# A change to a kernel

A Trainium2 kernel in Tile. Each change is traced through the code before it is run; then its result is given, and at the end why.

## The inputs

From the reference program:

~~~python
D_MODEL = 1024
BATCH = 1
SEQ = 2048
DEPTH = 1
D_MIX = 2 * D_MODEL
D_POOL = D_MIX // 2
D_MLSTM = D_MIX - D_POOL
POOL_WINDOWS = (2, 4, 8, 16)
N_POOL_GROUPS = len(POOL_WINDOWS)
POOL_GROUP_DIM = D_POOL // N_POOL_GROUPS
N_HEADS = 4
HEAD_DIM = D_MLSTM // N_HEADS
QKV_BLOCK = 4
N_QKV_BLOCKS = D_MLSTM // QKV_BLOCK
CONV_WIDTH = 5
CHUNK = 128
N_DIRS = 2
EPS = 1e-6
NEG_INF = -1e30
kernel_name = "hymba_pool_mlstm_bidir_block"
_drawn_inputs = setup_inputs
def setup_inputs(seed: int = 0) -> dict:
    key = jax.random.key(seed)
    ks = jax.random.split(key, 20)
    nrm = jax.random.normal
    f32 = jnp.float32
    x = nrm(ks[0], (BATCH, SEQ, D_MODEL), f32)
    norm_in_g = 1.0 + 0.1 * nrm(ks[1], (DEPTH, D_MODEL), f32)
    w_in = nrm(ks[2], (DEPTH, D_MODEL, 2 * D_MIX), f32) * D_MODEL ** -0.5
    pool_w = nrm(ks[3], (DEPTH, N_POOL_GROUPS, POOL_GROUP_DIM, POOL_GROUP_DIM), f32) * POOL_GROUP_DIM ** -0.5
    pool_scale = 1.0 + 0.1 * nrm(ks[4], (DEPTH, D_POOL), f32)
    conv_w = nrm(ks[5], (DEPTH, CONV_WIDTH, D_MLSTM), f32) * CONV_WIDTH ** -0.5
    conv_b = 0.01 * nrm(ks[6], (DEPTH, D_MLSTM), f32)
    w_q = nrm(ks[7], (DEPTH, N_QKV_BLOCKS, QKV_BLOCK, QKV_BLOCK), f32) * QKV_BLOCK ** -0.5
    w_k = nrm(ks[8], (DEPTH, N_QKV_BLOCKS, QKV_BLOCK, QKV_BLOCK), f32) * QKV_BLOCK ** -0.5
    w_v = nrm(ks[9], (DEPTH, N_QKV_BLOCKS, QKV_BLOCK, QKV_BLOCK), f32) * QKV_BLOCK ** -0.5
    w_gates = nrm(ks[10], (DEPTH, N_DIRS, 3 * D_MLSTM, 2 * N_HEADS), f32) * (3 * D_MLSTM) ** -0.5
    b_i = 0.1 * nrm(ks[11], (DEPTH, N_DIRS, N_HEADS), f32)
    b_f = jnp.linspace(3.0, 6.0, N_HEADS, dtype=f32) + 0.1 * nrm(ks[12], (DEPTH, N_DIRS, N_HEADS), f32)
    b_gates = jnp.concatenate([b_i, b_f], axis=-1)
    mh_norm_w = 1.0 + 0.1 * nrm(ks[13], (DEPTH, D_MLSTM), f32)
    skip_w = 1.0 + 0.1 * nrm(ks[14], (DEPTH, D_MLSTM), f32)
    w_out = nrm(ks[15], (DEPTH, D_MIX, D_MODEL), f32) * D_MIX ** -0.5
    norm_out_g = 1.0 + 0.1 * nrm(ks[16], (D_MODEL,), f32)
    return {"x": x, "norm_in_g": norm_in_g, "w_in": w_in, "pool_w": pool_w, "pool_scale": pool_scale,
            "conv_w": conv_w, "conv_b": conv_b, "w_q": w_q, "w_k": w_k, "w_v": w_v,
            "w_gates": w_gates, "b_gates": b_gates, "mh_norm_w": mh_norm_w, "skip_w": skip_w,
            "w_out": w_out, "norm_out_g": norm_out_g}
def setup_inputs(seed=0):
    import zlib
    import numpy as np
    out = dict(_drawn_inputs(seed))
    spreads = {}
    factors = {'conv_b': 4.176}
    for name, (base, spread) in spreads.items():
        noise = np.random.default_rng([zlib.crc32(name.encode()), seed]).standard_normal(out[name].shape)
        drawn = base * np.exp(spread * noise) if base else spread * noise
        out[name] = __import__('jax').numpy.asarray(drawn.astype(out[name].dtype))
    for name, factor in factors.items():
        out[name] = (out[name] * factor).astype(out[name].dtype)
    return out
~~~

## The kernel

This version passes the check below. Parts that the changes do not touch are left out, as marked.

~~~python
from contextlib import ExitStack
import numpy as np
import concourse.bass as bass
import concourse.tile as tile
from concourse import mybir
from concourse.masks import make_identity
from concourse._compat import with_exitstack
F32 = mybir.dt.float32
F32R = mybir.dt.float32r
AF = mybir.ActivationFunctionType
ALU = mybir.AluOpType
PSUM = bass.MemoryType.PSUM
DRAM = bass.MemoryType.DRAM
P = 128
S = 2048
D = 1024
KT = D // P
NB = 4
BT = S // NB
NH = 4
HD = 256
NC = S // P
E = HD + 2
# ... lines 24 to 27 left out
FIRST = 7 * P
HALO = S // 2 - FIRST + 2
def edge_factors():
    cols = []
    spans = []
    for w in WINDOWS:
        left = (w - 1) // 2
        right = w - 1 - left
# ... lines 36 to 42 left out
def hymba_block(ctx, tc, xT, x, w_in, wpxT, pool_w, bqT, bkT, bvT, bv, w_g, b_g, par, edge, w_out, g_out, out):
    nc = tc.nc
    def open_pool(stack, name, bufs=1, side="left", **kw):
        return stack.enter_context(tc.tile_pool(name=name, bufs=bufs, side=side, reuse_waits="tile", **kw))
    cpool = open_pool(ctx, "cpool")
    dram = ctx.enter_context(tc.tile_pool(name="dram", bufs=1, space=DRAM))
# ... lines 49 to 53 left out
    sz_s = dram.tile([8, P, S], F32, name="sz_s")
# ... lines 55 to 66 left out
    par_sb = cpool.tile([P, 8, 10], F32, name="par_sb")
# ... lines 68 to 72 left out
    ob = open_pool(ctx, "ob", bufs=4)
    pga = ExitStack()
    gap = open_pool(pga, "gap")
    gacc = gap.tile([P, NC, 16], F32, name="gacc")
    bg = gap.tile([P, 16], F32, name="bg")
    def split(src, hi, lo, lo_eng, hi_eng=None):
        if hi_eng is None:
            nc.scalar.copy(hi, src)
        else:
            hi_eng.tensor_copy(hi, src)
        lo_eng.tensor_tensor(lo, src, hi.bitcast(F32), op=ALU.subtract)
    PRODUCTS = ("P1", "P5", "P6", "P2", "P7", "P3", "P4")
    keep = ExitStack()
    kp = open_pool(keep, "kp")
# ... lines 87 to 91 left out
    ap = open_pool(ph1, "ap", side="right")
    psp = open_pool(ph1, "psp", side="right", space=PSUM)
    bstack = {k: ExitStack() for k in reversed(PRODUCTS)}
    bpool = {k: open_pool(stack, f"b{k}", side="right") for k, stack in bstack.items()}
    B, A, raw, sums = {}, {}, {}, {}
    ordered = []
    def pe(ins):
        return tc.keep_in_program_order(ins) if ordered else ins
    def load_raw(u):
# ... lines 101 to 107 stand in the diff
        a11, a12, a21, a22 = w1[:, :4], w1[:, 4:], w2[:, :4], w2[:, 4:]
        x, y, op_ = {"P5": lambda: (a21, a22, ALU.add), "P6": lambda: (sums["P5"], a11, ALU.subtract),
# ... lines 110 to 136 stand in the diff
        if k in ("P1", "P5", "P6"):
            pending.append(lambda: snap(k, ps))
        elif k == "P4":
            pending.append(lambda: put(1, 0, ps, None))
        else:
# ... lines 142 to 149 stand in the diff
            xs[t, kt] = pool.tile([P, BT], F32, name=f"x{t}{kt}")
            nc.sync.dma_start(out=xs[t, kt], in_=xT[2 * p + t][:, kt, :])
    def squares(t, kt):
        sq = ob.tile([P, BT], F32, name="op")
        nc.scalar.activation(sq, xs[t, kt], AF.Square)
        if kt == 0:
            rn[t] = xq[t].tile([P, BT], F32, name=f"rn{t}")
# ... lines 157 to 159 left out
    def norm_sums(pool, t):
        ss = psg.tile([P, 512], F32, name="pg")
        for i in range(4):
            nc.tensor.matmul(ss[:, i:i + 1], lhsT=rn[t][:, i * P:(i + 1) * P], rhs=ones[:, 0:1], start=True, stop=True)
        rs[t] = pool.tile([P, 4], F32, name=f"rs{t}")
        nc.vector.tensor_scalar(rs[t], ss[:, 0:4], 1.0 / D, EPS, op0=ALU.mult, op1=ALU.add)
        nc.gpsimd.tensor_tensor(rs[t], rs[t], mhalf, op=ALU.pow)
    def norm_spread(t):
        rb = psg.tile([P, BT], F32, name="pg")
        for i in range(4):
            nc.tensor.matmul(rb[:, i * P:(i + 1) * P], lhsT=rs[t][:, i:i + 1].to_broadcast([P, P]), rhs=ident,
                             start=True, stop=True)
        nc.scalar.copy(rn[t], rb)
# ... lines 173 to 227 stand in the diff
    def load_maps(p, i):
        mv = mvs[i] = hwp.tile([P, 2, 16 + P], F32, name="mv", bufs=4)
        if p:
# ... lines 231 to 233 left out
        for name, src in (("k", bkT), ("v", bvT)):
            t[name] = hwp.tile([P, P], F32, name=f"bl{name}")
            nc.sync.dma_start(out=t[name], in_=src[i])
        wq = t["q"] = hwp.tile([P, P + 48], F32, name="blq")
# ... lines 238 to 240 left out
    def make_maps(i):
        mv, t = mvs[i], small.pop(i)
# ... lines 243 to 246 left out
        nc.tensor.matmul(pg[:, P + 16:P + 32], lhsT=t["v"], rhs=wq[:, P + 32:], start=True, stop=True)
        nc.scalar.copy(mv[:, 0, :16], pg[:, P:P + 16])
        nc.scalar.mul(mv[:, 0, 16:], pg[:, :P], HD ** -0.5)
        nc.scalar.copy(mv[:, 1, :16], pg[:, P + 16:P + 32])
        nc.sync.dma_start(out=mv_s[i], in_=mv)
    def new_mx(p, i):
        mx = mxs[i] = mxp.tile([P, (HALO if p else 2) + S // 2 + (2 if p else 0)], F32, name="mx", bufs=3)
        if p:
            nc.sync.dma_start(out=mx[:, :HALO], in_=mt_s[i])
            nc.gpsimd.memset(mx[:, HALO + S // 2:], 0.0)
        else:
# ... lines 258 to 268 stand in the diff
    def conv_silu(p, i, a, n):
        c, m = cs[i, a], n * P
        nc.scalar.activation(c[:, :m], c[:, :m], AF.Silu, bias=par_sb[:, i, 5:6])
        nc.sync.dma_start(out=cT_s[i][:, a:a + m], in_=c[:, :m])
    def headwise(p, i, a, n, v):
        h, half, j = i // 2, i % 2, a // P
        src, off, dst = (mxs[i], at(p, a), v_s) if v else (cs.pop((i, a)), 0, kk_s)
        w = P + 2 if v and half else P
        st = sp.tile([P, 4, 16 + P + 2], F32, name="tokst", bufs=3)
        if w > P:
            nc.gpsimd.memset(st[:, :, 16 + P:17 + P], 1.0)
            nc.gpsimd.memset(st[:, :, 17 + P:], 0.0)
        for e2 in range(0, n, 2):
            m = min(2, n - e2)
            ps = psk.tile([P, 2, 16 + P], F32, name="hw")
            for e in range(m):
                o = off + (e2 + e) * P
                nc.tensor.matmul(ps[:, e, :], lhsT=src[:, o:o + P], rhs=mvs[i][:, v], start=True, stop=True)
            nc.scalar.copy(st[:, e2:e2 + m, :16 + P], ps[:, :m])
        gb = gacc[:, j:j + n, :]
        nc.gpsimd.tensor_tensor(gb, gb, st[:, :n, :16], op=ALU.add)
        nc.sync.dma_start(out=dst[h][:, j:j + n, half * P:half * P + w], in_=st[:, :n, 16:16 + w])
        if not v:
            toks[i, a] = st
    def keys_across(p, i, a, n):
        kk = toks.pop((i, a))
        ps = psk.tile([P, BT], F32, name="hw")
        for e in range(n):
            nc.tensor.transpose(ps[:, e * P:(e + 1) * P], kk[:, e, 16:16 + P], ident)
        kkT = sp.tile([P, BT], F32, name="kkTb", bufs=2)
        nc.scalar.copy(kkT[:, :n * P], ps[:, :n * P])
        nc.sync.dma_start(out=kkT_s[i][:, a:a + n * P], in_=kkT[:, :n * P])
    CHUNKS = (((0, 4), (4 * P, 3)), tuple((FIRST + 3 * n * P, 3) for n in range(3)))
    def put_mx(p, u):
        def put(e, t, ps, other):
            i = 2 * u[1] + e
# ... lines 305 to 307 left out
            a = at(p, p * S // 2 + t * BT)
            dst = mxs[i][:, a:a + BT]
            if other is None:
                nc.scalar.copy(dst, ps)
            else:
                nc.vector.tensor_tensor(dst, ps, other, op=ALU.add)
            if p == 0 and t == 1:
                nc.sync.dma_start(out=mt_s[i], in_=mxs[i][:, FIRST:])
        made = set()
        return put
    def put_z(p, u):
        def put(e, t, ps, other):
# ... lines 320 to 336 stand in the diff
                nc.gpsimd.memset(ux[:, W16 + S // 2:], 0.0)
                nc.gpsimd.tensor_copy(sz[:, :W8], szt[:, i])
            else:
                nc.gpsimd.memset(ux[:, W8:W16], 0.0)
        def put(e, t, ps, other):
            if not got:
                begin()
            ux, sz = got
            if e == 0:
# ... lines 346 to 354 stand in the diff
        i = u[1]
        g = i // 2
        win = WINDOWS[g]
        left = (win - 1) // 2
        if p == 0:
            nc.gpsimd.tensor_copy(uxt[:, i], ux[:, S // 2:S // 2 + W16])
            nc.gpsimd.tensor_copy(szt[:, i], sz[:, S // 2:S // 2 + W8])
        n_out = S // 2 + (W8 if p else -W8)
        xv = ux[:, :n_out + 2 * W8] if p else ux[:, W8:W8 + n_out + 2 * W8]
        sv = sz[:, :n_out] if p else sz[:, W8:W8 + n_out]
        tot, span, n = xv, n_out + 2 * W8, 1
# ... lines 366 to 372 stand in the diff
        o = W8 - left
        e0, nl, e1, nr = SPANS[g]
        if p:
            nc.vector.tensor_tensor(tot[:, o + n_out - nr:o + n_out], tot[:, o + n_out - nr:o + n_out],
                                    ed[:, e1:e1 + nr], op=ALU.mult)
        elif nl:
            nc.vector.tensor_tensor(tot[:, o:o + nl], tot[:, o:o + nl], ed[:, e0:e0 + nl], op=ALU.mult)
        nc.vector.scalar_tensor_tensor(xv[:, W8:W8 + n_out], in0=tot[:, o:o + n_out], scalar=1.0 / win,
                                       in1=xv[:, W8:W8 + n_out], op0=ALU.mult, op1=ALU.subtract)
        yield
        nc.vector.scalar_tensor_tensor(sv, in0=xv[:, W8:W8 + n_out], scalar=par_sb[:, i, 6:7], in1=sv,
                                       op0=ALU.mult, op1=ALU.mult)
        a = S // 2 - W8 if p else 0
        nc.sync.dma_start(out=yp_s[i][:, a:a + n_out], in_=sv)
    def gate_rows(gp):
# ... lines 388 to 397 left out
        nc.vector.scalar_tensor_tensor(e, in0=fx2, scalar=-1.0, in1=fx2, op0=ALU.mult, op1=ALU.max)
        nc.scalar.activation(e, e, AF.Exp, scale=-1.0)
# ... lines 400 to 402 left out
        nc.vector.tensor_tensor(z, z, e, op=ALU.mult)
        z2 = gp.tile([P, P], F32, name="z2")
        nc.vector.tensor_tensor(z2, z, z, op=ALU.mult)
        yield
        acc = gp.tile([P, P], F32, name="acc")
        nc.vector.tensor_scalar(acc, z2, 1.0 / 17, 1.0 / 15, op0=ALU.mult, op1=ALU.add)
# ... lines 409 to 414 stand in the diff
        lf = gp.tile([P, NC, 8], F32, name="lf")
        nc.vector.scalar_tensor_tensor(lf.rearrange("p a b -> p (a b)"), in0=acc, scalar=-2.0, in1=fx2,
                                       op0=ALU.mult, op1=ALU.add)
        yield
        lfr = gp.tile([P, 2, NC, 4], F32, name="lfr")
        lir = gp.tile([P, 2, NC, 4], F32, name="lir")
        nc.vector.tensor_copy(lfr[:, 0], lf[:, :, 0:4])
        nc.vector.tensor_copy(lir[:, 0], gacc[:, :, 0:4])
# ... lines 423 to 429 stand in the diff
        pb = psg.tile([P, 512], F32, name="pg")
        nc.tensor.matmul(pb[:, :64], lhsT=le, rhs=lfr2[:, :64], start=True, stop=True)
        nc.tensor.matmul(pb[:, 64:P], lhsT=ge, rhs=lfr2[:, 64:], start=True, stop=True)
        b_tok = gp.tile([P, P], F32, name="b_tok")
        nc.vector.tensor_copy(b_tok, pb[:, :P])
        nc.vector.tensor_tensor(a_tok, lir2, b_tok, op=ALU.subtract)
        yield
# ... lines 437 to 441 left out
        for n in (1, 2, 4, 8, 16, 32, 64):
            g2 = gp.tile([P, P], F32, name="g2", bufs=2)
            nc.vector.tensor_copy(g2, gT)
# ... lines 445 to 450 stand in the diff
        yield
        pr = psg.tile([P, 512], F32, name="pg")
        nc.tensor.matmul(pr[:, 0:1], lhsT=lfr2, rhs=ones[:, 0:1], start=True, stop=True)
# ... lines 454 to 456 left out
        yield
# ... lines 458 to 461 left out
        yield
        mrow = gp.tile([1, 2, NC + 1, 4], F32, name="mrow")
        nc.vector.memset(mrow, 0.0)
        la4 = rows[:, 0].rearrange("p (d s h) -> p d s h", d=2, s=NC)
        ll4 = rows[:, 1].rearrange("p (d s h) -> p d s h", d=2, s=NC)
        glr = gp.tile([1, 2, NC, 4], F32, name="glr")
# ... lines 468 to 473 stand in the diff
        decr = gp.tile([1, 2, NC, 4], F32, name="decr")
        nc.vector.tensor_tensor(decr, mpr, glr, op=ALU.subtract)
        flat = lambda t: t.rearrange("p a b c -> p (a b c)")
        nc.scalar.activation(flat(decr), flat(decr), AF.Exp)
        yield
# ... lines 479 to 485 left out
        yield
        ngl = gp.tile([P, 1], F32, name="ngl")
        nc.vector.tensor_scalar(ngl, mg[:, 1:2], -1.0, None, op0=ALU.mult)
# ... lines 489 to 492 left out
        nc.scalar.activation(wr, gm, AF.Exp, scale=-1.0, bias=mg[:, 0:1])
# ... lines 494 to 496 left out
        yield
# ... lines 498 to 501 left out
        nc.scalar.activation(em_tok, em_tok, AF.Exp, scale=-1.0)
        nc.vector.tensor_copy(ws_tok, pr[:, 2 * P:3 * P])
    events = {}
    def at_slot(g, where, what, *args):
        events.setdefault((g, where), []).append(lambda: what(*args))
    def run_events(g, where):
# ... lines 508 to 547 stand in the diff
    def fold_steps(n):
        for _ in range(n):
            next(folds, None)
    def start_gates():
        nonlocal psg
        pmp.close()
        left["g"] = ExitStack()
        gates["pool"] = open_pool(left["g"], "gp")
        psg = open_pool(left["g"], "psq", bufs=2, space=PSUM)
        gates["rows"] = gate_rows(gates["pool"])
    def gate_step():
        if "rows" in gates and next(gates["rows"], "end") == "end":
# ... lines 560 to 667 stand in the diff
    pga.close()
    cbp = open_pool(ctx, "cbp", bufs=16)
    wst = open_pool(ctx, "wst", bufs=3)
    psu = open_pool(ctx, "psu", space=PSUM)
# ... lines 672 to 681 stand in the diff
        t["kw"] = t["pool"].tile([P, HD], F32, name="kw")
        nc.scalar.activation(t["kw"], t["k"], AF.Copy, scale=ws_tok[:, t["r"]:t["r"] + 1])
    def update(t, prev, pool, name, bufs):
        ps = psu.tile([P, 2, 512], F32, name="upd")
        for m in range(2):
            ms = slice(m * P, (m + 1) * P)
            pe(nc.tensor.matmul(ps[:, m, :E], lhsT=t["kw"][:, ms], rhs=t["v"], start=True, stop=True))
        new = pool.tile([P, 2, E], F32, name=name, bufs=bufs)
        if prev is None:
            nc.vector.tensor_copy(new, ps[:, :, :E])
        else:
            r = t["r"]
            nc.vector.scalar_tensor_tensor(new, in0=prev, scalar=dec_bc[:, r:r + 1], in1=ps[:, :, :E],
                                           op0=ALU.mult, op1=ALU.add)
        return new
    cb, bkv = {}, {}
    def backward(h, j):
        cb[h, j - 1] = update(bkv.pop((h, j)), cb.get((h, j)), cbp, "cb", 16)
    op = go = None
# ... lines 701 to 712 stand in the diff
            backward(*f)
            if firsts and firsts[0] in bkv:
                weigh_keys(bkv[firsts[0]])
    weights, wo, chores = {}, {}, []
    def load_out(half, n, queue=nc.sync):
        staged = []
        def load(kt):
            k0 = half * D + kt * P
            staged.append(wst.tile([P, 512], F32, name="wost"))
            queue.dma_start(out=staged[-1], in_=w_out[k0:k0 + P, n * 512:(n + 1) * 512])
        def parts(kt):
            hi = wo[n].tile([P, 512], F32R, name=f"woh{kt}{n}")
            lo = wo[n].tile([P, 512], F32R, name=f"wol{kt}{n}")
            split(staged[kt], hi, lo, nc.vector)
            weights[half, n].append((hi, lo))
        weights[half, n] = []
        for i in range(10):
            if i < 8:
                chores.append(lambda kt=i: load(kt))
            if i > 1:
                chores.append(lambda kt=i - 2: parts(kt))
    ys = {}
    def load_y(half, j):
        js = slice(j * P, (j + 1) * P)
        y = yp.tile([P, 8, P], F32, name="y", bufs=1)
# ... lines 738 to 740 left out
        def part(k):
            ks = slice(k * 2, k * 2 + 2)
# ... lines 743 to 748 left out
    def out_product(y, half, n, o, nxt, last):
        yh, yl = finish_y(y)
        ps = pso.tile([P, 512], F32, name="po")
        for kt in range(8):
            while len(weights[half, n]) <= kt:
                chores.pop(0)()
            hi, lo = weights[half, n][kt]
# ... lines 756 to 770 left out
    def fillers():
        first = [(0, 0), (0, 1), (1, 0), (1, 1)]
        tiles = [(n, j) for j in range(2, NC - 2) for n in range(2)]
        last = [(n, j + NC - 2) for n, j in first]
        pooled = [(0, *p) for p in first + tiles + last]
        pieces = pooled + [(1, *p) for p in first + [(n, j) for j in range(2, NC) for n in range(2)]]
# ... lines 777 to 782 left out
        for i, (half, n, j) in enumerate(pieces):
# ... lines 784 to 790 left out
            nxt = keys[i + 1:i + (3 if keys[i + 1:i + 2] == keys[i:i + 1] else 2)]
# ... lines 792 to 819 left out
        for _ in range(n):
            if not next(parcels, None):
                break
    held = {}
    def load_step(h, j):
# ... lines 825 to 828 left out
                held[name] = fp.tile([P, 2, 2 * P], F32, name=name, bufs=2 if name == "kkT" else 3)
                nc.sync.dma_start(out=held[name], in_=src[hs, :, ts].rearrange("a p t -> p a t"))
        tj = slice((j % 2) * P, (j % 2 + 1) * P)
        kkT, cT, sz = (held[name][:, :, tj] for name in ("kkT", "cT", "sz"))
# ... lines 833 to 856 left out
            pe(nc.tensor.matmul(sT[:, :P], lhsT=a["kkT"][:, m, :], rhs=a["cT"][:, m, :], start=(m == 0),
                                stop=(m == 1)))
# ... lines 859 to 912 left out
        a["py"] = pss.tile([P, 2, P], F32, name="py")
        for m in range(2):
            pe(nc.tensor.transpose(a["py"][:, m, :], a["hh"][:, m * P:(m + 1) * P], ident))
# ... lines 916 to 927 left out
        eng.tensor_tensor(yt, yt, a["sz"], op=ALU.mult)
# ... lines 929 to 935 left out
    live = {}
    def get(s):
        return live.get(s) if 0 <= s < steps else None
    def behind(s):
        h, j = divmod(s, NC)
        return (h + 1, NC - j) if 0 <= h and h + 1 < NH and j else None
    ordered.append(True)
    yp = fp = None
    def room(k):
        nonlocal yp, fp
        if k == 1:
            wo[0] = open_pool(ctx, "wo0")
            load_out(0, 0, nc.scalar)
        elif k == 3:
            yp = open_pool(ctx, "yp", bufs=2)
            ys[0, 0] = load_y(0, 0)
        elif k == 5:
            fp = open_pool(ctx, "fp", bufs=3)
            live[0] = load_step(0, 0)
            live[1] = load_step(0, 1)
        for _ in range(6):
            if chores:
                chores.pop(0)()
# ... lines 959 to 976 stand in the diff
    ph1.close()
    tp = open_pool(ctx, "tp", bufs=2)
    wo[1] = open_pool(ctx, "wo1")
    pb = ExitStack()
    bp = open_pool(pb, "bp", bufs=2, side="right")
    psn = open_pool(ctx, "psn", space=PSUM)
    pss = open_pool(ctx, "pss", space=PSUM)
    V, G = nc.vector, nc.gpsimd
    order = (
        ("store", 3, V), ("denominators_2", 1), ("ratio_0", 1),
# ... lines 987 to 990 left out
        ("exponentials", -1), ("weigh", -2, G), ("normalise_0", 1), ("weigh_scores", -1), ("fill_rest", 0),
# ... lines 992 to 994 left out
    pieces = dict(
# ... lines 996 to 998 left out
        transposes=transpose_step, join=join, store=store_step)
    for n, piece in (("denominators", denominators), ("moments", moments), ("normalise", normalise)):
        pieces.update({f"{n}_{k}": lambda t, *e, k=k, piece=piece: piece(t, k, *e) for k in range(4)})
    backs = dict(back_keys=weigh_keys)
    def run(span):
# ... lines 1004 to 1068 left out
def kernel(**inputs):
# ... lines 1070 to 1072 left out
    arrays, args = {}, []
    for name, a in _layout(**{k: np.asarray(v) for k, v in inputs.items()}).items():
        a = np.ascontiguousarray(a)
        arrays[f"in_{name}"] = a
        args.append(nc.dram_tensor(f"in_{name}", a.shape, mybir.dt.from_np(a.dtype), kind="ExternalInput").ap())
# ... lines 1078 to 1082 left out
~~~

## The check

Each version is built for the chip and then run in the instruction-level simulator with its race detector on. The run must end, and the outputs must be finite and agree with the reference within bounds. A version can fail by a data race, a semaphore race, a deadlock, NaN or inf, wrong values, a read of memory that it has not written, or a refusal by the build. The simulator fills memory that was never written with NaN and refuses most reads of bytes that still belong to an earlier tile. Tile gives a tile its slot at its first write; tiles of one tag take their slots in the order in which the code first writes them, while other ready work may be reordered; a deadlock over slots is found when the kernel is built.

## Change 1, to the kernel above

~~~diff
--- before.py
+++ after.py
@@ -101,7 +101,7 @@
         kind, i = u
         n = {"m": 16, "z": 24}.get(kind)
         for e, t in enumerate((wp_s[i], w_in[8 + i]) if n is None else (w_in[n + 2 * i], w_in[n + 1 + 2 * i])):
-            raw[u, e] = ap.tile([P, KT, P], F32, name=f"w{e}")
+            raw[u, e] = ap.tile([P, KT, P], F32, name=f"w{e}", bufs=2)
             nc.sync.dma_start(out=raw[u, e], in_=t)
     def sum_a(u, k):
         w1, w2 = raw[u, 0], raw[u, 1]
@@ -110,27 +110,32 @@
                      "P7": lambda: (a11, a21, ALU.subtract), "P3": lambda: (a12, sums["P6"], ALU.subtract)}[k]()
         sums[k] = ap.tile([P, 4, P], F32, name="sum", bufs=3)
         nc.gpsimd.tensor_tensor(sums[k], x, y, op=op_)
-    def prepare_a(u, k):
+    def high_a(u, k):
         v = {"P1": raw[u, 0][:, :4], "P2": raw[u, 0][:, 4:], "P4": raw[u, 1][:, 4:]}
-        hi = ap.tile([P, 4, P], F32R, name=f"ah{k}")
-        lo = ap.tile([P, 4, P], F32R, name=f"al{k}")
-        split(v[k] if k in v else sums[k], hi, lo, nc.vector)
-        A[k] = (hi, lo)
-    banks, snaps, pending = {}, {}, []
+        v = v[k] if k in v else sums[k]
+        hi = ap.tile([P, 4, P], F32R, name="ah", bufs=4)
+        nc.scalar.copy(hi, v)
+        A[u, k] = (hi, v)
+    def low_a(u, k):
+        hi, v = A[u, k]
+        lo = ap.tile([P, 4, P], F32R, name="al", bufs=4)
+        nc.vector.tensor_tensor(lo, v, hi.bitcast(F32), op=ALU.subtract)
+        A[u, k] = (hi, lo)
+    banks, snaps, pending, late = {}, {}, [], []
     def snap(name, ps):
         snaps[name] = ap.tile([P, BT], F32, name=name)
         nc.scalar.copy(snaps[name], ps)
-    def product(k, put, middle):
+    def product(u, k, put, between):
         if k == "P1":
             banks["y"] = psp.tile([P, BT], F32, name="psy", bufs=2)
         bank = "x" if k == "P2" else "z" if k in ("P5", "P3") else "y"
         if k in ("P5", "P2"):
             banks[bank] = psp.tile([P, BT], F32, name=f"ps{bank}")
         ps, first = banks[bank], k in ("P1", "P5", "P2")
-        (ah, al), (bh, bl) = A.pop(k), B[k]
+        (ah, al), (bh, bl) = A.pop((u, k)), B[k]
         for q in range(4):
-            if q == 2:
-                middle()
+            if q:
+                between(q)
             for n, (l, r) in enumerate(((ah, bh), (ah, bl), (al, bh))):
                 pe(nc.tensor.matmul(ps, lhsT=l[:, q, :], rhs=r[:, q, :], start=(first and q == 0 and n == 0),
                                     stop=(q == 3 and n == 2), skip_group_check=not first))
@@ -142,8 +147,12 @@
             e, t, other = {"P2": (0, 0, "P1"), "P7": (1, 1, "P5"), "P3": (0, 1, "P6")}[k]
             pending.append(lambda: put(e, t, ps, snaps[other]))
     def read_banks():
+        last = late[:]
+        late.clear()
         while pending:
             pending.pop(0)()
+        for what in last:
+            what()
     xs, rn, rs, xq = {}, {}, {}, {}
     def load_x(pool, p, t):
         for kt in range(KT):
@@ -173,55 +182,68 @@
     def scale_x(t, kt):
         nc.vector.scalar_tensor_tensor(xs[t, kt], in0=xs[t, kt], scalar=par_sb[:, kt, 9:10], in1=rn[t], op0=ALU.mult,
                                        op1=ALU.mult)
-    def prepare_b(k):
+    def block(k, q):
+        return xs[{"P7": 1, "P3": 1}.get(k, 0), q + (4 if k in ("P2", "P3", "P4") else 0)]
+    def sum_b(k, eng):
+        for q in range(4):
+            x11, x12, x21, x22 = xs[0, q], xs[1, q], xs[0, 4 + q], xs[1, 4 + q]
+            x, y = {"P5": (x12, x11), "P6": (x22, x11), "P7": (x22, x12), "P4": (x21, x11)}[k]
+            eng.tensor_tensor(block(k, q), x, y, op=ALU.subtract)
+    def high_b(k):
         hi = bpool[k].tile([P, 4, BT], F32R, name=f"bh{k}")
         lo = bpool[k].tile([P, 4, BT], F32R, name=f"bl{k}")
         for q in range(4):
-            x11, x12, x21, x22 = xs[0, q], xs[1, q], xs[0, 4 + q], xs[1, 4 + q]
-            v = {"P1": x11, "P5": x11, "P6": x11, "P2": x21, "P7": x12, "P3": x22, "P4": x21}[k]
-            if k in ("P5", "P6", "P7", "P4"):
-                x, y = {"P5": (x12, x11), "P6": (x22, x11), "P7": (x22, x12), "P4": (x21, x11)}[k]
-                (nc.vector if k in ("P5", "P6") else nc.gpsimd).tensor_tensor(v, x, y, op=ALU.subtract)
-            split(v, hi[:, q], lo[:, q], nc.vector)
+            nc.scalar.copy(hi[:, q], block(k, q))
         B[k] = (hi, lo)
-    plan = [("m", i) for i in range(4)] + [("z", 0)] + [("p", i) for i in range(8)] + [("z", i) for i in range(1, 4)]
+    def low_b(k):
+        hi, lo = B[k]
+        for q in range(4):
+            nc.vector.tensor_tensor(lo[:, q], block(k, q), hi[:, q].bitcast(F32), op=ALU.subtract)
+    plan = [("m", 0), ("z", 0), ("m", 1), ("z", 1), ("m", 2), ("m", 3), *(("p", i) for i in range(8)), ("z", 2), ("z", 3)]
     pmp = ExitStack()
     psk = open_pool(pmp, "psk", bufs=3, space=PSUM)
     psg = open_pool(pmp, "psg", space=PSUM)
-    def fold(g):
-        pwh = fop.tile([P, 2, HD], F32R, name="pwh")
-        pwl = fop.tile([P, 2, HD], F32R, name="pwl")
-        for ct in range(2):
-            pw = fop.tile([P, HD], F32, name="wt", bufs=3)
-            nc.sync.dma_start(out=pw, in_=pool_w[g][:, ct, :])
-            split(pw, pwh[:, ct, :], pwl[:, ct, :], nc.gpsimd)
-        wts = {}
-        def load(kt):
-            wts[kt] = fop.tile([P, 2, P], F32, name="wt", bufs=3)
-            nc.sync.dma_start(out=wts[kt], in_=wpxT[g][:, :, kt * P:(kt + 1) * P])
-        def parts(kt):
-            wh = fop.tile([P, 2, P], F32R, name="wh", bufs=2)
+    def fold():
+        pws, wts, whs, pss_ = {}, {}, {}, {}
+        pieces = [(g, kt) for g in range(4) for kt in range(KT)]
+        def load(g, kt):
+            if kt == 0:
+                pw = fop.tile([P, 2, HD], F32, name="pw")
+                nc.sync.dma_start(out=pw, in_=pool_w[g])
+                pws[g] = pw
+            wts[g, kt] = fop.tile([P, 2, P], F32, name="wt", bufs=4)
+            nc.sync.dma_start(out=wts[g, kt], in_=wpxT[g][:, :, kt * P:(kt + 1) * P])
+        def high(g, kt):
+            wh = fop.tile([P, 2, P], F32R, name="wh", bufs=3)
             wl = fop.tile([P, 2, P], F32R, name="wlf", bufs=2)
-            split(wts.pop(kt), wh, wl, nc.gpsimd)
-            return wh, wl
-        load(0)
-        load(1)
-        nxt = parts(0)
-        yield
-        for kt in range(KT):
-            wh, wl = nxt
-            if kt + 2 < KT:
-                load(kt + 2)
-            if kt + 1 < KT:
-                nxt = parts(kt + 1)
-            ps = psk.tile([P, 2, P], F32, name="hw")
+            nc.scalar.copy(wh, wts[g, kt])
+            whs[g, kt] = wh, wl
+            if kt == 0:
+                pwh = fop.tile([P, 2, HD], F32R, name="pwh")
+                pwl = fop.tile([P, 2, HD], F32R, name="pwl")
+                pws[g] = pws[g], pwh, pwl
+        def low(g, kt):
+            wh, wl = whs[g, kt]
+            nc.gpsimd.tensor_tensor(wl, wts.pop((g, kt)), wh.bitcast(F32), op=ALU.subtract)
+            if kt == 0:
+                pw, pwh, pwl = pws[g]
+                split(pw, pwh, pwl, nc.gpsimd)
+        def multiply(g, kt):
+            wh, wl = whs.pop((g, kt))
+            _, pwh, pwl = pws[g]
+            ps = pss_[g, kt] = psk.tile([P, 2, P], F32, name="hw")
             for ct in range(2):
                 for n, (l, r) in enumerate(((wh, pwh), (wh, pwl), (wl, pwh))):
                     nc.tensor.matmul(ps, lhsT=l[:, ct, :], rhs=r[:, ct, :], start=(ct == 0 and n == 0),
                                      stop=(ct == 1 and n == 2))
+        def store(g, kt):
             st = fop.tile([P, 2, P], F32, name="st")
-            nc.scalar.copy(st, ps)
+            nc.scalar.copy(st, pss_.pop((g, kt)))
             nc.scalar.dma_start(out=wp_s[2 * g:2 * g + 2, :, kt, :].rearrange("c p n -> p c n"), in_=st)
+        for t in range(-3, len(pieces) + 1):
+            for lag, what in ((-3, load), (1, store), (0, multiply), (-1, low), (-2, high)):
+                if 0 <= t - lag < len(pieces):
+                    what(*pieces[t - lag])
             yield
     mvs, mxs, cs, small, toks = {}, {}, {}, {}, {}
     mxp = sp = hwp = zp = None
@@ -258,11 +280,12 @@
             nc.gpsimd.memset(mx[:, :2], 0.0)
     def at(p, t):
         return t - FIRST + 2 if p else t + 2
+    def conv_first(p, i, a, n):
+        m, o = n * P, at(p, a) - 2
+        c = cs[i, a] = sp.tile([P, 4 * P], F32, name="c", bufs=3)
+        nc.scalar.activation(c[:, :m], mxs[i][:, o:o + m], AF.Copy, scale=par_sb[:, i, 0:1])
     def conv(p, i, a, n):
-        mx, m = mxs[i], n * P
-        c = cs[i, a] = sp.tile([P, 4 * P], F32, name="c", bufs=3)
-        o = at(p, a) - 2
-        nc.vector.tensor_scalar(c[:, :m], mx[:, o:o + m], par_sb[:, i, 0:1], None, op0=ALU.mult)
+        mx, m, c, o = mxs[i], n * P, cs[i, a], at(p, a) - 2
         for t in range(1, 5):
             nc.vector.scalar_tensor_tensor(c[:, :m], in0=mx[:, o + t:o + t + m], scalar=par_sb[:, i, t:t + 1],
                                            in1=c[:, :m], op0=ALU.mult, op1=ALU.add)
@@ -320,17 +343,19 @@
             sz = ob.tile([P, BT], F32, name="op")
             if other is not None:
                 nc.vector.tensor_tensor(sz, ps, other, op=ALU.add)
-            nc.scalar.activation(sz, ps if other is None else sz, AF.Silu)
             a = p * S // 2 + t * BT
-            nc.scalar.dma_start(out=sz_s[2 * u[1] + e][:, a:a + BT], in_=sz)
+            def rest():
+                nc.scalar.activation(sz, ps if other is None else sz, AF.Silu)
+                nc.sync.dma_start(out=sz_s[2 * u[1] + e][:, a:a + BT], in_=sz)
+            rest() if other is None else late.append(rest)
         return put
     W16, W8 = 16, 8
     def put_p(p, u):
         i = u[1]
         got = []
         def begin():
-            ux = zp.tile([P, W16 + S // 2 + W8], F32, name="ux")
-            sz = zp.tile([P, W8 + S // 2], F32, name="sz")
+            ux = zp.tile([P, W16 + S // 2 + W8], F32, name="ux", bufs=1)
+            sz = zp.tile([P, W8 + S // 2], F32, name="sz", bufs=1)
             got.extend((ux, sz))
             if p:
                 nc.gpsimd.tensor_copy(ux[:, :W16], uxt[:, i])
@@ -346,9 +371,11 @@
                 nc.vector.tensor_tensor(ux[:, W16 + t * BT:W16 + (t + 1) * BT], ps, other, op=ALU.add)
             else:
                 dst = sz[:, W8 + t * BT:W8 + (t + 1) * BT]
-                if other is not None:
+                if other is None:
+                    nc.scalar.activation(dst, ps, AF.Silu)
+                else:
                     nc.vector.tensor_tensor(dst, ps, other, op=ALU.add)
-                nc.scalar.activation(dst, ps if other is None else dst, AF.Silu)
+                    late.append(lambda: nc.scalar.activation(dst, dst, AF.Silu))
         return put, got
     def pool(p, u, got):
         ux, sz = got
@@ -366,7 +393,7 @@
         while n < win:
             span -= n
             nxt = zp.tile([P, S // 2 + 3 * W8], F32, name="win")
-            (nc.gpsimd if n < 4 else nc.vector).tensor_tensor(nxt[:, :span], tot[:, :span], tot[:, n:n + span],
+            (nc.gpsimd if n < (2, 4, 2, 2)[g] else nc.vector).tensor_tensor(nxt[:, :span], tot[:, :span], tot[:, n:n + span],
                                                               op=ALU.add)
             tot, n = nxt, 2 * n
             yield
@@ -409,6 +436,8 @@
         for n in (13, 11, 9, 7, 5, 3, 1):
             nc.vector.tensor_tensor(acc, acc, z2, op=ALU.mult)
             nc.vector.tensor_scalar(acc, acc, 1.0 / n, None, op0=ALU.add)
+            if n == 7:
+                yield
         yield
         nc.vector.tensor_tensor(acc, acc, z, op=ALU.mult)
         nc.vector.tensor_scalar(fx2, fx2, 0.0, None, op0=ALU.min)
@@ -423,7 +452,8 @@
         for j in range(NC):
             nc.vector.tensor_copy(lfr[:, 1, NC - 1 - j, :], lf[:, j, 4:8])
             nc.gpsimd.tensor_copy(lir[:, 1, NC - 1 - j, :], gacc[:, j, 4:8])
-        yield
+            if j % 5 == 4:
+                yield
         lfr2 = lfr.rearrange("p a b c -> p (a b c)")
         lir2 = lir.rearrange("p a b c -> p (a b c)")
         yield
@@ -445,6 +475,8 @@
             nc.vector.tensor_tensor(g2[:64, n:], gT[:64, n:], gT[:64, :P - n], op=ALU.max)
             nc.vector.tensor_tensor(g2[64:, :P - n], gT[64:, :P - n], gT[64:, n:], op=ALU.max)
             gT = g2
+            if n in (2, 16):
+                yield
         yield
         la = gp.tile([P, 1], F32, name="la")
         nc.vector.reduce_max(la, aT, axis=mybir.AxisListType.X)
@@ -468,6 +500,8 @@
         for s in range(NC):
             nc.vector.tensor_tensor(glr[:, :, s, :], mrow[:, :, s, :], la4[:, :, s, :], op=ALU.max)
             nc.vector.tensor_tensor(mrow[:, :, s + 1, :], glr[:, :, s, :], ll4[:, :, s, :], op=ALU.add)
+            if s % 6 == 5:
+                yield
         yield
         mpr = gp.tile([1, 2, NC, 4], F32, name="mpr")
         nc.vector.tensor_copy(mpr, mrow[:, :, :NC, :])
@@ -508,40 +542,47 @@
         for e in events.pop((g, where), ()):
             e()
     SLOTS, UNITS = len(PRODUCTS), len(plan)
-    SUMS = {3: "P5", 4: "P6", 5: "P7", 6: "P3"}
-    NEXT = {3: ("P1",), 4: ("P5",), 5: ("P6", "P2"), 6: ("P7",)}
-    OWN = {0: "P3", 1: "P4"}
+    LAST = 10
     puts = {}
+    def order(U):
+        return ("P1", "P2", "P5", "P6", "P7", "P3", "P4") if U == 0 else PRODUCTS
+    def weights_of(g, what, *ks):
+        U, k = divmod(g, SLOTS)
+        if U < 2 * UNITS:
+            k = order(U)[k]
+            if not ks or k in ks:
+                what(plan[U % UNITS], k)
+    def begin_a(g):
+        weights_of(g, sum_a, "P5", "P6", "P7", "P3")
     def slot(g):
         U, k = divmod(g, SLOTS)
         p, n = divmod(U, UNITS)
-        u, nxt = plan[n], plan[(n + 1) % UNITS] if U + 1 < 2 * UNITS else None
+        u = plan[n]
         run_events(g, "top")
         if k == 0:
             puts[U] = (put_mx if u[0] == "m" else put_z)(p, u) if u[0] != "p" else pooled[p, n][0]
+        if k == 5 and U + 2 < 2 * UNITS:
+            load_raw(plan[(n + 2) % UNITS])
+        begin_a(g + 4)
         read_banks()
-        if k in OWN:
-            prepare_a(u, OWN[k])
-        if nxt and k == 1:
-            load_raw(nxt)
-        if nxt and k in SUMS:
-            sum_a(nxt, SUMS[k])
-            for x in NEXT[k]:
-                prepare_a(nxt, x)
+        weights_of(g + 2, low_a)
+        weights_of(g + 3, high_a)
         run_events(g, "pre")
-        product(PRODUCTS[k], puts[U], lambda: run_events(g, "mid"))
+        product(u, order(U)[k], puts[U], lambda q: run_events(g, q))
+        if U == 0 and order(U)[k] == "P2":
+            events.setdefault((4, "pre"), []).insert(0, pending.pop())
         run_events(g, "end")
     left = {}
     def open_m(p):
         nonlocal mxp, sp, hwp
         pm = left["m"] = ExitStack()
-        hwp = open_pool(pm, "hwp", bufs=2, side="right")
+        hwp = open_pool(pm, "hwp", bufs=2)
         mxp = open_pool(pm, "mxp")
         sp = open_pool(pm, "sp")
     def open_z():
         nonlocal zp
         left["z"] = ExitStack()
-        zp = open_pool(left["z"], "pp", bufs=2)
+        zp = open_pool(left["z"], "pp", bufs=2, side="right")
     def open_x(t):
         left["x", t] = ExitStack()
         xq[t] = open_pool(left["x", t], f"xq{t}")
@@ -560,108 +601,120 @@
             del gates["rows"]
             left["g"].close()
     gates, pooled = {}, {}
+    BEGIN = (tuple(7 + 7 * n // 2 for n in range(16)), tuple(7 + 7 * n // 3 for n in range(24)))
     for p in range(2):
         G = p * UNITS * SLOTS
-        for n in range(4):
-            g = G + (n + 1) * SLOTS
-            chunks = [(i, *c) for i in (2 * n, 2 * n + 1) for c in CHUNKS[p]]
-            for s, c in zip(range(6) if p else (0, 1, 3, 5), chunks):
-                at_slot(g + s, "pre", conv, p, *c)
-                at_slot(g + s + 1, "pre", conv_silu, p, *c)
-                at_slot(g + s + 2, "mid", headwise, p, *c, 0)
-                at_slot(g + s + 2, "end", headwise, p, *c, 1)
-                at_slot(g + s + 3, "mid", keys_across, p, *c)
+        ms = [n for n, u in enumerate(plan) if u[0] == "m"]
+        chunks = [(i, *c) for i in range(8) for c in CHUNKS[p]]
+        for s, c in zip(BEGIN[p], chunks):
+            at_slot(G + s, "pre", conv_first, p, *c)
+            at_slot(G + s + 1, "pre", conv, p, *c)
+            at_slot(G + s + 2, "pre", conv_silu, p, *c)
+            at_slot(G + s + 3, 2, headwise, p, *c, 0)
+            at_slot(G + s + 4, 2, headwise, p, *c, 1)
+            at_slot(G + s + 5, 2, keys_across, p, *c)
+        for n, unit in enumerate(ms):
             for e in range(2):
-                at_slot(g - SLOTS + 4 + e, "pre", load_maps, p, 2 * n + e)
+                at_slot(G + unit * SLOTS + 4 + e, "pre", load_maps, p, 2 * n + e)
                 if p == 0:
-                    at_slot(g - 1 + e, "end", make_maps, 2 * n + e)
+                    at_slot(G + unit * SLOTS + 6 + e, "end", make_maps, 2 * n + e)
         at_slot(G + 4, "top", open_m, p)
-        g = G + 5 * SLOTS + 2
+        g = G + BEGIN[p][-1] + 7
         at_slot(g, "top", lambda: left["m"].close())
         if p == 0:
-            at_slot(g, "top", lambda: fos.close())
             at_slot(g, "top", open_x, 0)
-        at_slot(g, "top", open_z)
-        if p:
+        else:
             at_slot(g, "top", start_gates)
-            for s in range(24):
+            for s in range(27):
                 at_slot(g + s, "end", gate_step)
-        for n in range(5, 13):
-            pooled[p, n] = put_p(p, plan[n])
-            steps_ = pool(p, plan[n], pooled[p, n][1])
-            for s in range(6):
-                at_slot(G + (n + 1) * SLOTS + s, "pre", next, steps_, None)
+        at_slot(G + 6 * SLOTS + 4, "top", open_z)
+        for n, u in enumerate(plan):
+            if u[0] == "p":
+                pooled[p, n] = put_p(p, u)
+                steps_ = pool(p, u, pooled[p, n][1])
+                for s, calls in enumerate(((1, 0, 1, 1), (2, 0, 1, 1), (1, 1, 2, 1), (1, 1, 2, 2))[u[1] // 2]):
+                    for _ in range(calls):
+                        at_slot(G + (n + 1) * SLOTS + s, "pre", next, steps_, None)
         if p == 0:
-            at_slot(G + 13 * SLOTS + 6, "top", lambda: left["z"].close())
+            at_slot(G + 14 * SLOTS + 4, "top", lambda: left["z"].close())
     E0 = UNITS * SLOTS
     at_slot(E0 - 42, "pre", lambda: load_x(xq[0], 1, 0))
+    at_slot(E0 - 20, "top", open_x, 1)
+    at_slot(E0 - 20, "pre", lambda: load_x(xq[1], 1, 1))
     for kt in range(KT):
-        at_slot(E0 - 35 + kt // 2, "pre", squares, 0, kt)
-        at_slot(E0 - 30 + kt // 2, "pre", scale_x, 0, kt)
-        at_slot(E0 - 12 + kt // 2, "pre", squares, 1, kt)
-        at_slot(E0 - 7 + kt // 4, "pre", scale_x, 1, kt)
-    at_slot(E0 - 31, "mid", lambda: norm_sums(xq[0], 0))
-    at_slot(E0 - 31, "end", norm_spread, 0)
-    at_slot(E0 - 15, "top", open_x, 1)
-    at_slot(E0 - 15, "pre", lambda: load_x(xq[1], 1, 1))
-    at_slot(E0 - 9, "end", lambda: norm_sums(xq[1], 1))
-    at_slot(E0 - 8, "end", norm_spread, 1)
-    for k, s in zip(PRODUCTS, (1, 3, 4, 5, 7, 9, 10)):
-        at_slot(E0 - 7 + s, "pre", prepare_b, k)
+        at_slot(E0 - 38 + kt, "pre", squares, 0, kt)
+        at_slot(E0 - 28 + kt, "pre", scale_x, 0, kt)
+        at_slot(E0 - 16 + kt // 2, "pre", squares, 1, kt)
+        at_slot(E0 - 10 + kt // 2, "pre", scale_x, 1, kt)
+    at_slot(E0 - 30, 2, lambda: norm_sums(xq[0], 0))
+    at_slot(E0 - 30, "end", norm_spread, 0)
+    at_slot(E0 - 12, 2, lambda: norm_sums(xq[1], 1))
+    at_slot(E0 - 12, "end", norm_spread, 1)
+    V, G = nc.vector, nc.gpsimd
+    for s, what, *args in ((-6, high_b, "P1"), (-5, low_b, "P1"), (-5, sum_b, "P5", V), (-4, high_b, "P5"),
+                           (-3, low_b, "P5"), (-3, sum_b, "P6", V), (-2, high_b, "P6"), (-1, low_b, "P6"),
+                           (-2, sum_b, "P7", G), (-1, high_b, "P2"), (0, low_b, "P2"), (0, high_b, "P7"),
+                           (1, low_b, "P7"), (1, sum_b, "P4", G), (1, high_b, "P3"), (2, low_b, "P3"),
+                           (2, high_b, "P4"), (3, low_b, "P4")):
+        at_slot(E0 + s, "pre", what, *args)
     def close_x():
         left["x", 1].close()
         left["x", 0].close()
     events[E0 + 4, "top"].insert(0, close_x)
     events[4, "top"].insert(0, close_x)
     fos = ExitStack()
-    fop = open_pool(fos, "fop")
-    folds = (None for g in range(4) for _ in fold(g))
-    for s in range(6):
-        at_slot(s, "end", fold_steps, 2)
-    for s in (7, 8, 12, 13, 14, 15, 19, 20):
-        at_slot(s, "end", fold_steps, 2)
+    fop = open_pool(fos, "fop", side="right")
+    folds = fold()
+    events[4, "top"].insert(0, lambda: (fold_steps(40), fos.close()))
     warm = psg.tile([P, 512], F32, name="pg")
     for i in range(11):
         nc.tensor.matmul(warm[:, :P], lhsT=ones, rhs=ones, start=True, stop=True)
     schedule = tc.manual_schedule(engines={ENG.PE, ENG.DVE, ENG.Activation, ENG.Pool})
     with schedule:
-        fold_steps(1)
         open_x(0)
         open_x(1)
         load_x(xq[0], 0, 0)
         load_raw(plan[0])
+        fold_steps(3)
         load_x(xq[1], 0, 1)
         for kt in range(KT):
             squares(0, kt)
-            fold_steps(1)
         norm_sums(xq[0], 0)
+        fold_steps(1)
         norm_spread(0)
-        prepare_a(plan[0], "P1")
-        for k in ("P5", "P6", "P7"):
-            sum_a(plan[0], k)
+        for g in range(4):
+            begin_a(g)
+        weights_of(0, high_a)
+        weights_of(1, high_a)
         for kt in range(4):
             scale_x(0, kt)
-        prepare_b("P1")
+        high_b("P1")
+        weights_of(0, low_a)
+        low_b("P1")
+        for kt in range(4, KT):
+            scale_x(0, kt)
+        high_b("P2")
+        weights_of(1, low_a)
+        low_b("P2")
+        fold_steps(2)
+        weights_of(2, high_a)
         for kt in range(KT):
             squares(1, kt)
-        norm_sums(xq[1], 1)
-        norm_spread(1)
-        fold_steps(2)
-        for kt in range(4):
-            scale_x(1, kt)
-        for k in ("P5", "P6", "P2", "P7"):
-            prepare_a(plan[0], k)
-        sum_a(plan[0], "P3")
-        for s, what in enumerate((("P5",), ("P6",), ("P2", "P7"), ("P3", "P4"))):
-            if s == 0:
-                rest = [lambda kt=kt, t=t: scale_x(t, kt) for kt in range(4, KT) for t in range(2)]
-            for k in what:
-                at_slot(s, "pre", prepare_b, k)
-        for e in reversed(rest):
-            events[0, "pre"].insert(1, e)
+        at_slot(1, "pre", lambda: norm_sums(xq[1], 1))
+        at_slot(1, "end", norm_spread, 1)
+        at_slot(1, "end", fold_steps, 6)
+        at_slot(1, "end", load_raw, plan[1])
+        for s, what, *args in (*((2, scale_x, 1, kt) for kt in range(4)), (2, fold_steps, 2), (2, sum_b, "P5", V),
+                               (2, high_b, "P5"), (2, low_b, "P5"), *((2, scale_x, 1, kt) for kt in range(4, KT)),
+                               (2, sum_b, "P7", G), (2, sum_b, "P6", V), (2, high_b, "P6"), (2, low_b, "P6"),
+                               (2, sum_b, "P4", G), (2, high_b, "P7"), (2, low_b, "P7"),
+                               (3, high_b, "P3"), (3, low_b, "P3"), (3, high_b, "P4"), (3, low_b, "P4")):
+            at_slot(s, "pre", what, *args)
+        at_slot(2, "end", fold_steps, 6)
+        at_slot(3, "end", fold_steps, 6)
         nc.sync.dma_start(out=bg, in_=b_g.partition_broadcast(P))
         nc.gpsimd.tensor_copy(gacc, bg[:, None, :].broadcast_to([P, NC, 16]))
-        for g in range(2 * E0 - 15):
+        for g in range(2 * E0 - LAST):
             slot(g)
     left["z"].close()
     keep.close()
@@ -672,10 +725,10 @@
     pso = open_pool(ctx, "pso", bufs=2, space=PSUM)
     def row(d, j, h):
         return j * 4 + h if d == 0 else 64 + (NC - 1 - j) * 4 + h
-    def load_kv(pool, d, h, j):
-        k = pool.tile([P, HD], F32, name="kk", bufs=2)
+    def load_kv(pool, d, h, j, more=0):
+        k = pool.tile([P, HD], F32, name="kk", bufs=2 + more)
         nc.sync.dma_start(out=k, in_=kk_s[h][:, j, :])
-        v = pool.tile([P, E], F32, name="v", bufs=3)
+        v = pool.tile([P, E], F32, name="v", bufs=3 + more)
         nc.sync.dma_start(out=v, in_=v_s[h][:, j, :])
         return dict(k=k, v=v, r=row(d, j, h), pool=pool)
     def weigh_keys(t):
@@ -701,12 +754,12 @@
     firsts = [(0, j) for j in range(NC - 1, 0, -1)]
     pb = ExitStack()
     bp = open_pool(pb, "bz", bufs=2, side="right")
-    for f in firsts[:2]:
-        bkv[f] = load_kv(bp, 1, *f)
+    for f in firsts[:4]:
+        bkv[f] = load_kv(bp, 1, *f, 2)
     def next_backward():
         if firsts:
-            if len(firsts) > 2:
-                bkv[firsts[2]] = load_kv(bp, 1, *firsts[2])
+            if len(firsts) > 4:
+                bkv[firsts[4]] = load_kv(bp, 1, *firsts[4], 2)
             f = firsts.pop(0)
             if "kw" not in bkv[f]:
                 weigh_keys(bkv[f])
@@ -959,18 +1012,17 @@
         if k == 4:
             finish_y(ys[0, 0])
     with tc.manual_schedule(engines={ENG.PE, ENG.DVE, ENG.Activation, ENG.Pool}):
-        for g in range(2 * E0 - 15, 2 * E0):
+        for g in range(2 * E0 - LAST, 2 * E0 - LAST + 4):
+            for where in ("pre", 1, 2, 3):
+                at_slot(g, where, next_backward)
+        for g in range(2 * E0 - LAST, 2 * E0):
             k = g - (2 * E0 - SLOTS)
             if k < 0:
                 slot(g)
-                next_backward()
-                next_backward()
                 continue
+            slot(g)
             if k == 0:
-                while firsts:
-                    next_backward()
                 pb.close()
-            slot(g)
             bstack[PRODUCTS[k]].close()
             room(k)
         read_banks()
~~~

### Trace

1. Diff, in order.
- `w{e}`: `bufs=2`; loads move two units ahead.
- `prepare_a` splits into `high_a`/`low_a`, tags `ah`, `al`, 4 slots each, `A` keyed by `(u, k)`.
- `product` calls `between(q)` for q 1 to 3; `late` defers Silu work.
- `prepare_b` splits into `sum_b`, `high_b`, `low_b`.
- `plan` mixes "m" and "z" units.
- `fold` becomes one pipeline over 32 pieces (tags `pw`, `wt`, `wh`, `wlf`, `pwh`, `pwl`, `st`).
- `conv` splits off `conv_first` on ScalarE.
- `put_z`, `put_p`: late Silu; `ux`, `sz` get one slot.
- Pool sums change engine; gate generator gets more yields.
- `slot` has lookahead 4/3/2; unit 0 has its own product order.
- Pool sides change: `hwp` left, `pp` and `fop` right.
- `BEGIN` spreads the conv/headwise chunks.
- Second-pass x and B preparation is moved; prologue rewritten.
- `load_kv` gets more slots, and the backward steps are placed inside slots.

2. `raw`. Unit U's last reader is P4's `low_a`, called as `weights_of(g + 2, low_a)` in its slot 4. `load_raw(plan[(n + 2) % UNITS])` comes at slot 5, so two buffers rotate with every reader issued before the overwrite. Unit 1 is loaded at slot 1 "end", and its first reads are in slot 4.

3. `ah`: at slot g, `high_a` writes g+3 while g, g+1 and g+2 are live: four of four. `al`: g, g+1, g+2. `sum`, 3 slots: in unit 0, P5, P6 and P7 fill them. P3's sum at slot 1 reuses P5's, whose last read is `low_a(2)` in slot 0. Next P5 at slot 4 reuses P6's, last read at slot 1. No wait points forward here.

4. Unit 0 order is P1, P2, P5, P6, P7, P3, P4. Is P2's output written before `mxp` exists? `events.setdefault((4, "pre"), []).insert(0, pending.pop())` moves that put to slot 4, after `open_m` at the top of slot 4. `snaps["P1"]` is next replaced at slot 8 and `psx` is next needed at slot 10, so both still hold unit 0's data.

5. B in place. P5 puts x12-x11 in `xs[0,q]` after `low_b("P1")`; P6 overwrites it after `low_b("P5")`; P7 overwrites x12 after P5 read it; P4 overwrites x21 after `low_b("P2")`. In pass 2, `high_b("P1")` at E0-6 follows the last P1 product at E0-7, and P4's at E0+2 follows E0-1. Values agree with the old formulas.

6. `fold`: 36 yields; 26 steps are asked for, then 40 more at the top of slot 4 before `fos.close()`. At t=7 `multiply` of piece 7 comes before `low` of piece 8, which writes the single `pwh`. With `wh` at 3 slots, `multiply` t is issued before `high` t+2. The pipeline drains in its order, and `wp_s` is first loaded at slot 33.

7. Now `mx`, still `bufs=3`. Who holds the three slots under the new plan? "m" units are U = 0, 2, 4, 5. P2's put is issued in slot 7U+4 (e=0) and P7's in slot 7U+5 (e=1), through `read_banks()` but for unit 0's P2 put (step 4). The first writes are therefore:
- i=0, 1: slots 4, 5
- i=2, 3: slots 18, 19
- i=4, 5: slots 32, 33
- i=6, 7: slots 39, 40

8. Last reads in pass 0. `BEGIN[0]` is 7, 10, 14, 17, 21, 24, 28, 31, 35, 38, 42, 45, 49, 52, 56, 59, with two chunks per i. The V headwise, with `src = mxs[i]`, is at s+4. The last reads are: i=0 slot 14, i=1 slot 21, i=2 slot 28, i=3 slot 35, i=4 slot 38+4 = 42, i=5 slot 49.

9. Rotation: i=3 at slot 19 takes i=0's (free after 14). i=4 at 32 takes i=1's (21). i=5 at 33 takes i=2's (28). i=6 at 39 takes i=3's (35). i=7 at slot 40 needs i=4's, whose reader is in slot 42. At slot 40, i=4, 5 and 6 are all live, so any choice among three slots fails.

10. Can the slot-42 reader run ahead? It is `at_slot(G + s + 4, 2, headwise, p, *c, 1)`, called from `between(2)` inside product 42, after that product's q=0 and q=1 matmuls on TensorE. Those read `al` for index 42, written by `low_a` in slot 40 on VectorE. In slot 40, `read_banks()` comes before `weights_of(g + 2, low_a)`. The P7 put is `nc.vector.tensor_tensor(dst, ps, other, op=ALU.add)` into `mxs[7]`, earlier on the same VectorE queue. All four compute engines are under `tc.manual_schedule`, so neither can overtake.

11. The circle: VectorE's write of `mxs[7]` waits for release of `mxs[4]`. That release waits for TensorE's V matmuls in slot 42; TensorE waits for `al` of index 42; this stands behind the blocked VectorE write. The elided lines 305 to 307 hold the call of `new_mx`. A call no later than the first put cannot move the slot-42 read, and a write of `mxs[7]` at slot 40 is printed in any case.

12. Did the old layout need more than three? There, unit n's first buffer had its V headwise at +3 of the next unit, and the next two were first written at +4 and +5. Three sufficed; the spread chunks together with adjacent units 4 and 5 break it. Pass 1 repeats it: i=4 has chunks at 35, 37, 39, so its last V read is at 43, again after 40.

13. Other places, briefly. `mv`, 4 slots: i=7 is written near slot 42 and takes i=3's, last used in 35. `c`, 3 slots: chunk n+3 starts 10 or 11 slots later in pass 0, well after chunk n's K headwise at s+3. The "m" pools close at slot 66, after the last event at 64. `zp` opens at slot 46 before the first "p" put in that slot. For `mx` no such spacing exists.

14. Weighing: one fault was found, certain on every order that the manual schedule permits. The other rotations and in-place updates traced above close. The forecast is a slot deadlock over tag `mx` at unit 5's P7 output, found when the kernel is built. The space total of the new pools cannot be formed from the printed lines, so a refusal for space remains a small alternative.

Verdict before the run: it deadlocks (chance of passing: 4 in 100).

### Result

The version deadlocked.

~~~text
DeadlockException: Deadlock detected!
Tile w0_2459 (needed by I-2460, InstDMACopy from kernel.py::105) is waiting for a slot of tag 'w0' (without tag= or offset=, a tile's tag is its name) of pool 'ap' (bufs=2); all of that tag's slots are held by w0_1960, w0_2212.
Tile mx_2218 (needed by I-2219, InstMemset from kernel.py::280) is waiting for a slot of tag 'mx' (without tag= or offset=, a tile's tag is its name) of pool 'mxp' (bufs=3); all of that tag's slots are held by mx_1915, mx_1966, mx_2169.
Tile w1_2461 (needed by I-2462, InstDMACopy from kernel.py::105) is waiting for a slot of tag 'w1' (without tag= or offset=, a tile's tag is its name) of pool 'ap' (bufs=2); all of that tag's slots are held by w1_1962, w1_2214.
If the tiles on a line above must be live at the same time, raise bufs= for their tag or give some of them another tag.
  line 1131, in kernel: with tile.TileContext(nc) as tc:
~~~

## Trying a fix

Steps 7 to 11 found this fault: `mx_2218` is `mxs[7]`, and `mx_1915`, `mx_1966` and `mx_2169` are `mxs[4]`, `mxs[5]` and `mxs[6]`. The `w0` and `w1` lines are later loads behind that block. Unit `("m", 3)` must come later; a fourth `mx` buffer would cost space.

~~~diff
--- before.py
+++ after.py
@@ -200,5 +200,5 @@
         for q in range(4):
             nc.vector.tensor_tensor(lo[:, q], block(k, q), hi[:, q].bitcast(F32), op=ALU.subtract)
-    plan = [("m", 0), ("z", 0), ("m", 1), ("z", 1), ("m", 2), ("m", 3), *(("p", i) for i in range(8)), ("z", 2), ("z", 3)]
+    plan = [("m", 0), ("z", 0), ("m", 1), ("z", 1), ("m", 2), ("p", 0), ("m", 3), *(("p", i) for i in range(1, 8)), ("z", 2), ("z", 3)]
     pmp = ExitStack()
     psk = open_pool(pmp, "psk", bufs=3, space=PSUM)
@@ -628,5 +628,5 @@
             for s in range(27):
                 at_slot(g + s, "end", gate_step)
-        at_slot(G + 6 * SLOTS + 4, "top", open_z)
+        at_slot(G + 5 * SLOTS + 4, "top", open_z)
         for n, u in enumerate(plan):
             if u[0] == "p":
~~~

`mxs[6]` and `mxs[7]` are now first written in slots 46 and 47, after the last reads of `mxs[3]` (35, 36 in pass 1) and `mxs[4]` (42, 43). Their chunks still start at 49 and 56, after the data of slots 48 and 49. The pool `pp` opens at 39, and the last "p" unit stays at 13. No buffer is added, but the overlap of `pp` with the "m" pools may already be too large, or another rotation may have been hidden. Chance of passing: 66 in 100.

The patched version passed the check.

The run confirms that three `mx` buffers suffice with ("m", 3) at unit 6; on a chip the patched version was not run. The patch cures the fault for the check. It gives up the adjacency of the last two "m" units, and `pp` opens one unit earlier. The cause's "must come later" is too strong: one more `mx` buffer would break the circle too. Neither hunk was tested alone.

## Why change 1 failed

The deciding rule, that a tile waits until a slot of its tag is free, comes from the message. Under `manual_schedule` the release must not stand behind the write that waits for it.

Before the change three slots sufficed. Each unit's first buffer had its last V read at +3 of the next unit, or +4 in the second pass, before that unit's second buffer was first written at +5. The second buffer's own last V read came only at +7, ahead of its reuse in the unit after.

On a chip. The build stops while the instructions are being ordered, so no program exists and nothing reaches a chip.

The trace in hindsight. The forecast was right. Steps 7 to 10 decided it.

Step 12 is false for the second pass: "had its V headwise at +3 of the next unit". There the first buffer's three chunks began at 0, 1, 2, so the last V read was at +4, "end". Three slots still sufficed, since the reuse came at +5.

Step 11 rested on left-out lines 305 to 307 for the `new_mx` call and began the circle at VectorE's write. The message names the Pool memset instead; the rest of the circle stands. The `w0` and `w1` waits were not foreseen.

The patched version settles the doubt over space: it keeps every buffer count of the change and was not refused.

To carry over. When work that reads a rotating tile is spread over more slots and its producing units are reordered under a manual schedule, tabulate first write and last read for every tile of the tag. Do it for both passes and compare the live count with `bufs`, above all where two producing units become adjacent.
